# A change to a kernel

A Trainium2 kernel in raw Bass. Each change is traced through the code before it is run; then its result is given, and at the end why.

## The inputs

From the reference program:

~~~python
D_MODEL = 1024
BATCH = 1
SEQ = 1024
DEPTH = 1
DEC_BATCH = 8
DEC_SEQ = 4
PAST_LEN = 512
PAGE_SIZE = 128
NSA_HEADS = 8
NSA_KV_HEADS = 2
NSA_GROUP = NSA_HEADS // NSA_KV_HEADS
NSA_HEAD_DIM = 64
NSA_WIDTH = NSA_HEADS * NSA_HEAD_DIM
NSA_KV_WIDTH = NSA_KV_HEADS * NSA_HEAD_DIM
CMP_BLOCK = 32
CMP_STRIDE = 16
CMP_HIDDEN = 2 * NSA_HEAD_DIM
SEL_BLOCK = 64
SEL_TOPN = 16
WINDOW = 512
GLA_HEADS = 4
GLA_KEY_WIDTH = D_MODEL // 2
GLA_VAL_WIDTH = D_MODEL
GLA_DK = GLA_KEY_WIDTH // GLA_HEADS
GLA_DV = GLA_VAL_WIDTH // GLA_HEADS
GLA_GATE_RANK = 16
GLA_GATE_TAU = 16.0
GLA_CHUNK = 32
Q_BLOCK = 128
NORM_EPS = 1e-6
NEG_INF = -1e30
TINY = 1e-30
FORCE_BONUS = 1e4
IN_SIZES = (NSA_WIDTH, 6 * NSA_KV_WIDTH, 3 * NSA_HEADS, NSA_WIDTH, GLA_KEY_WIDTH, GLA_KEY_WIDTH, GLA_VAL_WIDTH, GLA_GATE_RANK, GLA_VAL_WIDTH, 2 * D_MODEL)
D_IN = NSA_WIDTH * 2 + 6 * NSA_KV_WIDTH + 3 * NSA_HEADS + 2 * GLA_KEY_WIDTH + 2 * GLA_VAL_WIDTH + GLA_GATE_RANK + 2 * D_MODEL
~~~

The reference program's inputs, by name, type and shape:

~~~text
x_prompt: float32 [1, 1024, 1024]
x_sample: float32 [8, 4, 1024]
cache_k_cmp: float32 [1, 40, 128, 2, 64]
cache_v_cmp: float32 [1, 40, 128, 2, 64]
cache_k_slc: float32 [1, 40, 128, 2, 64]
cache_v_slc: float32 [1, 40, 128, 2, 64]
cache_k_win: float32 [1, 8, 512, 2, 64]
cache_v_win: float32 [1, 8, 512, 2, 64]
state_gla: float32 [1, 8, 4, 128, 256]
page_table: int32 [8, 4]
norm_g: float32 [1, 1024]
w_in: float32 [1, 1024, 6952]
phi_k_pe: float32 [1, 32, 64]
phi_k_w1: float32 [1, 2048, 128]
phi_k_w2: float32 [1, 128, 64]
phi_v_pe: float32 [1, 32, 64]
phi_v_w1: float32 [1, 2048, 128]
phi_v_w2: float32 [1, 128, 64]
gla_alpha_up: float32 [1, 16, 512]
gla_alpha_b: float32 [1, 512]
gla_norm_g: float32 [1, 256]
w_branch_a: float32 [1, 512, 1024]
w_branch_b: float32 [1, 1024, 1024]
w_out: float32 [1, 1024, 1024]
final_norm_g: float32 [1024]
~~~

## The kernel

This version passes the check below. Parts that the changes do not touch are left out, as marked.

~~~python
from contextlib import ExitStack
import concourse.bass as bass
from concourse import mybir
F32 = mybir.dt.float32
FR = mybir.dt.float32r
I32 = mybir.dt.int32
ALU = mybir.AluOpType
ACT = mybir.ActivationFunctionType
AX = mybir.AxisListType.X
P = 128
D = 1024
KT = D // P
# ... lines 13 to 36 left out
def hybrid_step(nc, a, outs):
# ... lines 38 to 46 left out
    lasting |= {"w_loaded0", "w_loaded1", "w_loaded2", "w_high", "w_low", "f_done", "u_done", "f_act", "f_dve"}
    def sem(name):
        if name not in sem_names:
            sem_names[name] = spare.pop() if spare else ctx.enter_context(
                nc.semaphore(name if stage == 0 else f"{name}_{stage}"))
        return sem_names[name]
# ... lines 53 to 59 left out
    def at(name, shape, offset, dt=F32):
# ... lines 61 to 68 left out
    with ctx:
        ps = ctx.enter_context(nc.psum_tensor("ps", [P, 8, 512], F32))
        ident = at("ident", [P, P], 0)
# ... lines 72 to 81 left out
        RING = HH + 67584
        raw = at("w_raw", [P, 2, KT * P], RING)
        wH = at("wH", [P, 2, KT * P], RING + 12288, FR)
# ... lines 85 to 100 left out
        pbase = small[:, 160:161].bitcast(I32)
# ... lines 102 to 129 left out
            return [(slice(0, P), HD * g, HD, vin[:, :, c0 + 256 * g + HD * r:c0 + 256 * g + HD * r + HD])
                    for g in range(G)]
        class Tile:
            def __init__(self, kind, i, parts, kt=KT, m=P, thirds=(0, 1, 2)):
                self.kind, self.i, self.parts, self.kt, self.m, self.thirds = kind, i, parts, kt, m, thirds
        tiles = [Tile("key", j, w_cols(w_in, C_KV + P * c)) for j, c in enumerate((0, 1, 2, 4, 3, 5))]
        NKEY = len(tiles)
        tiles += [Tile("q", r, w_pair(C_Q, r)) for r in range(R)]
        tiles += [Tile("ga", 0, [(slice(0, P), 0, HD, vin[:, :, C_GATE:C_GATE + HD]),
                                 (slice(0, P), HD, RANK, vin[:, :, C_AL:C_AL + RANK])], m=HD + RANK)]
        FIRST = len(tiles)
        for h in range(GH):
            tiles += [Tile("gq", h, w_cols(w_in, C_QG + P * h)), Tile("gk", h, w_cols(w_in, C_KG + P * h))]
            tiles += [Tile("gv", 2 * h + j, w_cols(w_in, C_VG + P * (2 * h + j))) for j in range(2)]
        tiles += [Tile("za", r, w_pair(C_ZA, r)) for r in range(R)]
        tiles += [Tile("zb", f, w_cols(w_in, C_ZB + P * f)) for f in range(KT)]
        tiles += [Tile("ma", f, w_cols(w_in, C_MRG + P * f)) for f in range(KT)]
        tiles += [Tile("mb", f, w_cols(w_in, C_MRG + D + P * f)) for f in range(KT)]
        spilled = {(t.kind, t.i): n for n, t in enumerate(tiles[FIRST:])}
        late = [("mb", KT - 1), ("gv", 0), ("gv", 1)]
        for h in range(1, GH):
            late += [("gq", h), ("gk", h), ("gv", 2 * h), ("gv", 2 * h + 1)]
        for kind, i in late:
            t = tiles[FIRST + spilled[kind, i]]
            t.thirds = (0, 1)
            tiles.append(Tile(kind, i, t.parts, thirds=(2,)))
        NT = len(tiles)
        todo = [(c, n) for c in range(FIRST, NT) for n in tiles[c].thirds]
        NLATE = len(late)
        def spill_of(kind, i):
            return p_spill[spilled[kind, i]]
        class Ring:
            def __init__(self, tiles, raw, wH, wL, nraw, whole, of=""):
                self.tiles, self.raw, self.wH, self.wL, self.nraw, self.whole, self.of = tiles, raw, wH, wL, nraw, whole, of
            def load(self, eng, c):
                if c >= self.nraw:
                    eng.wait_ge(sem(f"{self.of}w_low"), c - self.nraw + 1)
                self.start(eng, c)
            def start(self, eng, c):
                t = self.tiles[c]
                view = self.raw[:, c % self.nraw, 0:t.kt * t.m].rearrange("p (k c) -> p k c", c=t.m)
                for rows, col, n, src in t.parts:
                    eng.dma_start(view[rows, :, col:col + n], src).then_inc(sem(f"{self.of}w_loaded{c % self.nraw}"), 16)
            def loaded(self, eng, c):
                eng.wait_ge(sem(f"{self.of}w_loaded{c % self.nraw}"),
                            16 * sum(len(t.parts) for t in self.tiles[c % self.nraw:c + 1:self.nraw]))
            def high(self, act, c):
                self.loaded(act, c)
                if c >= 2:
                    self.tile_done(act, c - 2)
                    act.wait_ge(sem(f"{self.of}w_low"), c - 1)
                n = self.tiles[c].kt * self.tiles[c].m
                nc.scalar.activation(self.wH[:, c % 2, 0:n], self.raw[:, c % self.nraw, 0:n], ACT.Copy)\
                    .then_inc(sem(f"{self.of}w_high"), 1)
            def low(self, dve, c):
                dve.wait_ge(sem(f"{self.of}w_high"), c + 1)
                if c >= 2:
                    self.tile_done(dve, c - 2)
                n = self.tiles[c].kt * self.tiles[c].m
                nc.vector.tensor_tensor(self.wL[:, c % 2, 0:n], self.raw[:, c % self.nraw, 0:n],
                                        self.wH[:, c % 2, 0:n].bitcast(F32), ALU.subtract).then_inc(sem(f"{self.of}w_low"), 1)
            def tile_done(self, eng, c):
                if c < self.whole:
                    eng.wait_ge(sem(f"{self.of}f_done"), c + 1)
                else:
                    eng.wait_ge(sem("u_done"), sum(len(t.thirds) for t in self.tiles[self.whole:c + 1]))
            def products_of(self, kind, c, n, bank, xH, xL, start, stop):
                t = self.tiles[c]
                w = self.wL if kind == "rest of w" else self.wH
                x = xL if kind == "rest of x" else xH
                for k in range(t.kt):
                    mm = nc.tensor.matmul(ps[0:t.m, bank, 0:NF], w[:, c % 2, t.m * k:t.m * k + t.m], x[n][:, k, :],
                                          start=start and k == 0, stop=stop and k == t.kt - 1)
                return mm
            def products(self, c, n, bank, xH, xL, k0=0, k1=KT):
                t = self.tiles[c]
                for k in range(k0, min(k1, t.kt)):
                    for i, (w, x) in enumerate(((self.wH, xH), (self.wH, xL), (self.wL, xH))):
                        mm = nc.tensor.matmul(ps[0:t.m, bank, 0:NF], w[:, c % 2, t.m * k:t.m * k + t.m],
                                              x[n][:, k, :], start=(k == 0 and i == 0),
# ... lines 210 to 215 stand in the diff
        kcT = at("kcT", [P, 2, TOK], REST + 34560)
        vT = at("vT", [P, 2, TOK], REST + 43008)
        x_all = at("x_all", [P, TILES, D], REST + 51456)
        ktok = at("ktok", [P, TILES, 512], REST + 51456)
        NSTG = 5
        stg = at("stg", [P, NSTG, NF], REST + 89248)
        junk1 = at("junk1", [P, D], REST + 92416)
        grow1 = at("grow1", [1, D], REST + 101152)
        NPG = 4
        pages = at("pages", [P, NPG, 512], REST + 101152)
        kc = at("kc", [P, R, G, 64], REST + 81600)
        vc = at("vc", [P, P], REST + 83648)
        kcs = at("kcs", [P, DB, NCS], REST + 84160)
        vcs = at("vcs", [NCS, DB, P], REST + 85152)
        def fm_tile(j):
            return (kcT[:, 0, :], kcT[:, 1, :], kT[:, 0, :], kT[:, 1, :], vT[:, 0, :], vT[:, 1, :])[j]
        def gather_cmp(pool, n):
            if n >= NPG:
                pool.wait_ge(sem("pT_done"), n - NPG + 1)
            src = a[("cache_k_cmp", "cache_v_cmp")[n // DB]].rearrange("o n (s j) g d -> (o n s) (j g d)", j=4)
            pool.indirect_dma_start(pages[:, n % NPG, :], None, src,
                                    bass.IndirectOffsetOnAxis(ap=idx[:, n % DB:n % DB + 1], axis=0))\
                .then_inc(sem(f"page_loaded{n % NPG}"), 16)
        w1 = at("w1", [P, 16, P], REST + 43008)
        w1L = at("w1L", [P, 16, P], REST + 43008, FR)
        w1H = [at("w1Ha", [P, 8, P], RING + 8192, FR), at("w1Hb", [P, 8, P], REST + 96288, FR)]
        bsumw = at("bsumw", [P, P], REST + 79040)
        ones = small[:, 56:57]
        def load_w1(eng, kv):
            eng.dma_start(w1[:, :, :], a[("phi_k_w1", "phi_v_w1")[kv]][0].rearrange("(s p) c -> p s c", p=P))\
                .then_inc(sem("w1_loaded"), 16)
        def w1_high(act, kv):
            act.wait_ge(sem("w1_loaded"), 16 * (kv + 1))
            for j in range(2):
                nc.scalar.activation(w1H[j][:, :, :], w1[:, 8 * j:8 * j + 8, :], ACT.Copy).then_inc(sem("w1_high"), 1)
        def bias_rows(dve, link, kv):
            dve.wait_ge(sem("w1_loaded"), 16 * (kv + 1))
            if kv == 1:
                dve.wait_ge(sem("hid_done"), 1)
            for s in range(16):
                col = pe2[:, kv, s:s + 1]
                if s == 0:
                    ins = nc.vector.tensor_scalar(bsumw[:, :], w1[:, s, :], col, None, ALU.mult)
                else:
                    ins = nc.vector.scalar_tensor_tensor(out=bsumw[:, :], in0=w1[:, s, :], scalar=col, in1=bsumw[:, :],
                                                         op0=ALU.mult, op1=ALU.add)
                link(ins)
            dve.sem_inc(sem("bias_rows"), 1)
        def w1_low(dve, kv):
            for j in range(2):
                dve.wait_ge(sem("w1_high"), 2 * kv + j + 1)
                nc.vector.tensor_tensor(w1L[:, 8 * j:8 * j + 8, :], w1[:, 8 * j:8 * j + 8, :],
                                        w1H[j][:, :, :].bitcast(F32), ALU.subtract).then_inc(sem("w1_low"), 1)
        NU = 3 * NP
        NE = NU - NLATE
        unit = {"pe": 0, "act": 0, "dve": 0, "sp": 0}
        def unit_of(u):
            c, n = todo[u]
            return c, n, tiles[c], 3 - u % 2 if u < NE else 2
        def gated_before(u):
            return sum(unit_of(v)[2].kind in ("za", "zb") for v in range(u))
        def unit_out(eng, u):
            if unit_of(u)[2].kind in ("za", "zb"):
                eng.wait_ge(sem("f_dve"), gated_before(u + 1))
            else:
                eng.wait_ge(sem("f_act"), u + 1)
        def slot_stored(eng, u):
            if u >= NSTG:
                eng.wait_ge(sem(f"p_stored{u % NSTG}"), 16 * (u // NSTG))
        def units(name, count):
            first = unit[name]
            unit[name] = min(NU, first + count)
            return range(first, unit[name])
        made = {"act": FIRST + 2, "dve": FIRST + 2}
        def tiles_by(u):
            c, n, t, bank = unit_of(u)
            return min(NT, c + 2 + (n == t.thirds[-1]))
        def rounded_weights(act, u):
            while made["act"] < tiles_by(u):
                ring.high(act, made["act"])
                made["act"] += 1
        def weight_rests(dve, u):
            while made["dve"] < tiles_by(u):
                ring.low(dve, made["dve"])
                made["dve"] += 1
        def pe_units(pe, count=1):
            for u in units("pe", count):
                c, n, t, bank = unit_of(u)
                if n == t.thirds[0]:
                    pe.wait_ge(sem("w_low"), c + 1)
                if u >= 2:
                    unit_out(pe, u - 2)
                if u >= NE:
                    unit_out(pe, u - 1)
                ring.products(c, n, bank, hH, hL).then_inc(sem("u_done"), 1)
        def act_units(act, count=1, weights=True):
            for u in units("act", count):
                c, n, t, bank = unit_of(u)
                act.wait_ge(sem("u_done"), u + 1)
                slot_stored(act, u)
                func = ACT.Sigmoid if t.kind in ("za", "zb", "ma", "mb") else ACT.Copy
                nc.scalar.activation(stg[:, u % NSTG, :], ps[:, bank, 0:NF], func,
                                     scale=DK ** -0.5 if t.kind == "gq" else 1.0).then_inc(sem("f_act"), 1)
                if weights:
                    rounded_weights(act, u)
        def dve_units(dve, count=1, weights=True):
            for u in units("dve", count):
                c, n, t, bank = unit_of(u)
                if t.kind in ("za", "zb"):
                    dve.wait_ge(sem("f_act"), u + 1)
                    z, x = stg[:, u % NSTG, :], ps[:, bank, 0:NF]
                    if t.kind == "za":
                        ins = nc.vector.tensor_tensor(z, x, z, ALU.mult)
                    else:
                        ins = nc.vector.scalar_tensor_tensor(out=z, in0=x, scalar=gn_col[:, t.i % 2:t.i % 2 + 1], in1=z,
                                                             op0=ALU.mult, op1=ALU.mult)
                    ins.then_inc(sem("f_dve"), 1)
                if weights:
                    weight_rests(dve, u)
        def sp_units(sp, count=1):
            for u in units("sp", count):
                c, n, t, bank = unit_of(u)
                if n == t.thirds[0] and c + 3 < NT:
                    ring.load(sp, c + 3)
                unit_out(sp, u)
                sp.dma_start(spill_of(t.kind, t.i)[:, NF * n:NF * n + NF], stg[:, u % NSTG, :])\
                    .then_inc(sem(f"p_stored{u % NSTG}"), 16)
        norm_groups = tuple((t, t + 1) for t in range(PT - 1)) + ((PT - 1, TILES),)
        x_bank = (0, 2, 6, 6, 1, 6, 6, 6, 2)
        nth_turned = {t: n for n, t in enumerate((0, 1, 2, 3, 4, 5, 6, 8, 7), 1)}
        def xT_of(t):
            if t == PT:
                return ps[:, x_bank[t], 0:KT * ST].rearrange("p (k c) -> p k c", c=ST)
            return ps[:, x_bank[t]:x_bank[t] + 2, :].rearrange("p b (k c) -> p (b k) c", c=P)
        def keys_turned(c):
            return range(TILES)[2 * (c - NKEY):2 * (c - NKEY) + 2] if c >= NKEY else range(0)
        joined = ExitStack()
        block = joined.enter_context(nc.Block())
        @block.tensor
        def _(pe):
            def turn_x(t):
                n = rows_of(t)
                pe.wait_ge(sem("xn_ready"), t + 1)
                if x_needs[t]:
                    pe.wait_ge(sem("h_low"), x_needs[t])
                for k in range(KT):
                    mm = nc.tensor.transpose(xT_of(t)[:, k, 0:n], x_all[0:n, t, P * k:P * k + P], ident[0:n, 0:n])
                mm.then_inc(sem("xT_done"), 1)
            x_needs = (0, 0, 0, 3, 2, 4, 6, 7, 5)
            def tile(c):
                if c >= 1:
                    pe.wait_ge(sem("w_low"), c + 1)
                if c >= 2:
                    pe.wait_ge(sem("t_act"), c - 1)
                for n in range(3):
                    mm = ring.products(c, n, 3 * (c % 2) + n, hH, hL)
                    if n < 2:
                        for t in keys_turned(c)[n:n + 1]:
                            turn_keys(t)
                mm.then_inc(sem("f_done"), 1)
            def spread_g():
                pe.wait_ge(sem("ng_loaded"), 16)
                for j in range(2):
                    mm = nc.tensor.matmul(ps[:, 4 + j, :], tri[0:1, :], grow1[:, 512 * j:512 * j + 512],
                                          start=True, stop=True)
                mm.then_inc(sem("ng_spread"), 1)
            def first_tiles():
# ... lines 383 to 391 stand in the diff
                pe.wait_ge(sem("w_low"), 1)
                part("rest of w", 0, 0)
                pe.wait_ge(sem("h_low"), 3)
                part("rest of x", 0, 0, stop=True)
                turn_x(3)
                pe.wait_ge(sem("w_high"), 2)
                part("high", 1, 0, start=True)
                turn_x(4)
                pe.wait_ge(sem("w_low"), 2)
                part("rest of w", 1, 0)
                turn_x(5)
                part("rest of x", 1, 0, stop=True)
                pe.wait_ge(sem("h_high"), 6)
                pe.wait_ge(sem("h_low"), 5)
                part("high", 0, 1, start=True)
                part("rest of w", 0, 1)
                pe.wait_ge(sem("h_low"), 6)
                turn_x(6)
                part("rest of x", 0, 1, stop=True)
                pe.wait_ge(sem("xn_ready"), TILES)
                part("high", 1, 1, start=True)
                turn_x(8)
                turn_x(7)
                part("rest of w", 1, 1)
                part("rest of x", 1, 1, stop=True)
                pe.wait_ge(sem("h_low"), TILES)
                ring.products(0, 2, 2, hH, hL).then_inc(sem("f_done"), 1)
                ring.products(1, 2, 5, hH, hL).then_inc(sem("f_done"), 1)
            def turn_keys(t):
                n = rows_of(t)
                if t == 0:
                    pe.wait_ge(sem("t_act"), NKEY)
                if t >= 1:
                    pe.wait_ge(sem("ktok_copied"), t)
                    pe.wait_ge(sem("v_copied"), t)
                for j in range(6):
                    mm = nc.tensor.transpose(ps[0:n, 6 + j // 4, P * (j % 4):P * (j % 4) + P],
                                             fm_tile(j)[:, P * t:P * t + n], ident[:, :])
                mm.then_inc(sem("tok_done"), 1)
            def turn_gates():
                for t in range(TILES):
                    n = rows_of(t)
                    mm = nc.tensor.transpose(ps[0:n, 7, 24 * t:24 * t + 24], gaT[0:24, P * t:P * t + n],
                                             ident[0:24, 0:24])
                mm.then_inc(sem("gate_done"), 1)
            pe.wait_ge(sem("consts"), 3)
            first_tiles()
            for c in range(2, FIRST):
                tile(c)
            pe.wait_ge(sem("t_act"), FIRST - 1)
            pe_units(pe)
            pe.wait_ge(sem("t_act"), FIRST)
            turn_gates()
            pe.wait_ge(sem("ga_low"), 1)
            pe_units(pe, 8)
        @block.gpsimd
        def _(pool):
            pool.memset(ssq, 1.0).then_inc(sem("consts"), 1)
            pool.memset(eps_col, EPS).then_inc(sem("eps_set"), 1)
            for m in (ident, tri):
                pool.memset(m[:, :], 0.0 if m is ident else 1.0).then_inc(sem("consts0"), 1)
            pool.wait_ge(sem("consts0"), 2)
            pool.affine_select(out=ident[:, :], in_=ident[:, :], compare_op=ALU.not_equal, fill=1.0,
                               base=0, pattern=[[-1, P]], channel_multiplier=1).then_inc(sem("consts"), 1)
            pool.affine_select(out=tri[:, :], in_=tri[:, :], compare_op=ALU.is_ge, fill=0.0,
                               base=0, pattern=[[1, P]], channel_multiplier=-1).then_inc(sem("consts"), 1)
            for r in range(R):
                for g in range(G):
                    pool.memset(slope[:, G * r + g:G * r + g + 1], slope_of(r, g)).then_inc(sem("slopes"), 1)
            pool.wait_ge(sem("slopes"), H)
            for g in range(G):
                for r in range(R):
                    pool.memset(qs_col[HD * g:HD * g + HD, r:r + 1], -HD ** -0.5 / slope_of(r, g))\
                        .then_inc(sem("qscales"), 1)
                pool.wait_ge(sem("qscales"), R * (g + 1))
            for q in range(4):
                pool.iota(pbase[32 * q:32 * q + 32, :], pattern=[[0, 1]], base=0,
# ... lines 469 to 474 stand in the diff
            pool.dma_start(gn_col, a["gla_norm_g"].rearrange("o (k p) -> p (o k)", p=P),
                           allow_slow_non_contiguous=True).then_inc(sem("vectors"), 16)
            for v, name in enumerate(("phi_k_pe", "phi_v_pe")):
                for par in range(2):
                    pool.dma_start(pe2[HD * par:HD * par + HD, v, :],
                                   a[name][0].rearrange("(s q) d -> q d s", q=2)[par],
                                   allow_slow_non_contiguous=True).then_inc(sem("vectors"), 16)
            pool.dma_start(pt_all, a["page_table"].rearrange("b g -> (b g)").unsqueeze(0)
                           .to_broadcast([P, DB * NPAGES])).then_inc(sem("table"), 16)
            pool.wait_ge(sem("gS_zero"), 1)
            pool.wait_ge(sem("idx_ready"), 1)
            for n in range(NPG):
                gather_cmp(pool, n)
        @block.vector
        def _(dve):
            link = linker(dve, "dve_link")
            g_rows = ps[:, 4:6, :].rearrange("p b c -> p (b c)")
            def normed(i):
                t0, t1 = norm_groups[i]
                dve.wait_ge(sem("sd_ready"), i + 1)
                link(nc.vector.reciprocal(rstd[:, t0:t1], rstd[:, t0:t1]))
                if i == 0:
                    dve.wait_ge(sem("ng_spread"), 1)
                for t in range(t0, t1):
                    n = rows_of(t)
                    x = x_all[0:n, t, :]
                    nc.vector.scalar_tensor_tensor(out=x, in0=x, scalar=rstd[0:n, t:t + 1], in1=g_rows[0:n, :],
                                                   op0=ALU.mult, op1=ALU.mult).then_inc(sem("xn_ready"), 1)
            def low_of_h(t):
                dve.wait_ge(sem("h_high"), nth_turned[t])
                for x, c, w, off in pieces(t):
                    ins = nc.vector.tensor_tensor(hL[x][:, :, c:c + w], xT_of(t)[:, :, off:off + w],
                                                  hH[x][:, :, c:c + w].bitcast(F32), ALU.subtract)
                ins.then_inc(sem("h_low"), 1)
            normed(0)
# ... lines 510 to 515 stand in the diff
            normed(3)
            ring.low(dve, 1)
            normed(4)
            normed(5)
            low_of_h(3)
            low_of_h(4)
            low_of_h(5)
            normed(6)
            normed(7)
            low_of_h(6)
            low_of_h(8)
            low_of_h(7)
            dve.wait_ge(sem("table"), 16)
            dve.wait_ge(sem("pbase"), 4)
            for q in range(NPAGES):
                rr = slice(32 * q, 32 * q + 32)
                link(nc.vector.tensor_scalar(
                    idx[rr, :], pt_all[rr, :].rearrange("p (b g) -> p b g", g=NPAGES)[:, :, q],
                    32, None, ALU.mult))
                link(nc.vector.tensor_tensor(idx[rr, :], idx[rr, :], pbase[rr, :].to_broadcast([32, DB]), ALU.add))
            dve.sem_inc(sem("idx_ready"), 1)
            for c in range(FIRST):
                for t in keys_turned(c):
                    n = rows_of(t)
                    dve.wait_ge(sem("tok_done"), t + 1)
                    nc.vector.tensor_copy(ktok[0:n, t, :], ps[0:n, 6, :]).then_inc(sem("ktok_copied"), 1)
                ring.low(dve, c + 2)
            dve.wait_ge(sem("gS_zero"), 1)
            dve.wait_ge(sem("t_act"), FIRST)
            b = 3 * ((FIRST - 1) % 2)
            nc.vector.tensor_tensor(split3(gS[96:112, :]), ps[64:80, b:b + 3, 0:NF],
                                    split3(gS[64:80, :].bitcast(F32)), ALU.subtract).then_inc(sem("ga_low"), 1)
            dve.wait_ge(sem("vectors"), 16 * 6)
            link(nc.vector.memset(ones, 1.0))
            dve_units(dve, 5)
            bias_rows(dve, link, 0)
            w1_low(dve, 0)
            dve_units(dve, 4)
        @block.scalar
        def _(act):
            def squares(i):
                for t in range(*norm_groups[i]):
                    n = rows_of(t)
                    act.wait_ge(sem(f"x_loaded{t}"), 16)
                    if t >= 1:
                        act.wait_ge(sem("squares"), t)
                    nc.scalar.activation(junk1[0:n, 0:D], x_all[0:n, t, :], ACT.Square,
                                         accum_out=ssq[0:n, t:t + 1]).then_inc(sem("squares"), 1)
            def root(i):
                t0, t1 = norm_groups[i]
                act.wait_ge(sem("squares"), t1)
                nc.scalar.activation(rstd[:, t0:t1], ssq[:, t0:t1], ACT.Sqrt, bias=eps_col, scale=1.0 / D)\
                    .then_inc(sem("sd_ready"), 1)
            def high_of_h(t):
                act.wait_ge(sem("xT_done"), nth_turned[t])
                for x, c, w, off in pieces(t):
                    ins = nc.scalar.activation(hH[x][:, :, c:c + w], xT_of(t)[:, :, off:off + w], ACT.Copy)
                ins.then_inc(sem("h_high"), 1)
            act.dma_start(grow1[:, :], a["norm_g"]).then_inc(sem("ng_loaded"), 16)
            act.wait_ge(sem("consts"), 1)
            act.wait_ge(sem("eps_set"), 1)
            nc.scalar.activation(rstd[:, TILES - 1:TILES], ssq[:, 0:1], ACT.Sqrt).then_inc(sem("table_ready"), 1)
            act.wait_ge(sem("table_ready"), 1)
            for i in range(3):
# ... lines 580 to 586 stand in the diff
            root(3)
            ring.high(act, 1)
            squares(4)
            root(4)
            squares(5)
            root(5)
            high_of_h(3)
            high_of_h(4)
            squares(6)
            root(6)
            high_of_h(5)
            squares(7)
            root(7)
            high_of_h(6)
            high_of_h(8)
            high_of_h(7)
            act.wait_ge(sem("qscales"), H)
            act.wait_ge(sem("gS_zero"), 1)
            for c in range(FIRST):
                for t in keys_turned(c):
                    n = rows_of(t)
                    act.wait_ge(sem("tok_done"), t + 1)
                    nc.scalar.activation(vtok[0:n, t, :], ps[0:n, 7, 0:256], ACT.Copy).then_inc(sem("v_copied"), 1)
                ring.high(act, c + 2)
                t = tiles[c]
                act.wait_ge(sem("f_done"), c + 1)
                if t.kind == "ga":
                    nc.scalar.activation(split3(gS[64:80, :]), ps[64:80, 3 * (c % 2):3 * (c % 2) + 3, 0:NF], ACT.Copy)\
                        .then_inc(sem("ga_high"), 1)
                    nc.scalar.activation(split3(gaT[:, :]), banks(c % 2, 32), ACT.Copy).then_inc(sem("t_act"), 1)
                    continue
                if t.kind == "q":
                    dst, scale = qT[:, t.i, :], qs_col[:, t.i:t.i + 1]
                else:
                    dst, scale = fm_tile(t.i), 1.0
                nc.scalar.activation(split3(dst), banks(c % 2, t.m), ACT.Copy, scale=scale).then_inc(sem("t_act"), 1)
            act_units(act)
            act.wait_ge(sem("gate_done"), 1)
            nc.scalar.activation(gate[:, 0:PT, :], ps[:, 7, 0:24 * PT].rearrange("p (t c) -> p t c", c=24),
                                 ACT.Sigmoid).then_inc(sem("gate_ready"), 1)
            nc.scalar.activation(gate[0:ST, PT, :], ps[0:ST, 7, 24 * PT:24 * PT + 24], ACT.Sigmoid)\
                .then_inc(sem("gate_ready"), 1)
            act_units(act, 4)
            w1_high(act, 0)
            act_units(act, 4)
        @block.sync
        def _(sp):
            def load_x(t):
                src = a["x_prompt"][0, P * t:P * t + P, :] if t < PT else \
                    a["x_sample"].rearrange("b s d -> (b s) d")
                sp.dma_start(x_all[0:rows_of(t), t, :], src).then_inc(sem(f"x_loaded{t}"), 16)
            load_x(0)
            load_x(1)
            load_x(2)
            ring.load(sp, 0)
            load_x(3)
            load_x(4)
            ring.load(sp, 1)
            for t in range(5, TILES):
                load_x(t)
            ring.load(sp, 2)
            def store_tokens():
                for j, (pd, sd) in enumerate(((p_kc, s_kc), (p_vc, s_vc), (p_ks, s_ks), (p_kw, s_kw),
                                              (p_vs, s_vs), (p_vw, s_vw))):
                    src, col = (ktok, P * j) if j < 4 else (vtok, P * (j - 4))
                    win = j in (3, 5)
                    t0 = PT - WIN // P if win else 0
                    name = "ktok_stored" if j < 4 else "stored"
                    store(sp, pd[0, 0].rearrange("(t p) g d -> p t (g d)", p=P), src[:, t0:PT, col:col + P], name)
                    if not win:
                        store(sp, sd[0].rearrange("b s g d -> (b s) (g d)"), src[0:ST, PT, col:col + P], name)
                    else:
                        for b in range(DB):
                            store(sp, sd[0, b, WIN - DS:WIN].rearrange("s g d -> s (g d)"),
                                  src[DS * b:DS * b + DS, PT, col:col + P], name)
            for c in range(FIRST):
                ring.load(sp, c + 3)
                if c == 3:
                    for src, dst in ((a["cache_k_win"], s_kw), (a["cache_v_win"], s_vw)):
                        store(sp, dst[0, :, 0:WIN - DS].rearrange("b s g d -> b (s g d)"),
# ... lines 667 to 685 left out
        def _(pe):
            def turn(st):
                for n in range(NB * st, NB * st + NB):
# ... lines 689 to 692 left out
                    for j in range(4):
                        mm = nc.tensor.transpose(ps[:, turn_bank(n, j % 2), P * (j // 2):P * (j // 2) + P],
                                                 pages[:, n % NPG, P * j:P * j + P], ident[:, :])
# ... lines 696 to 698 left out
            def hidden(st):
# ... lines 700 to 707 left out
                for s in range(16):
                    wH, wL = w1H[s // 8][:, s % 8, :], w1L[:, s, :]
                    c0 = ROW * (4 * (s % 2) + s // 2 % 4) + s // 8
                    for i, (w, x) in enumerate(((wH, xH), (wH, xL), (wL, xH))):
# ... lines 712 to 886 left out
        def _(act):
            copy = lambda dst, src: nc.scalar.activation(dst, src, ACT.Copy)
# ... lines 889 to 937 left out
            nc.scalar.activation(gS[0:16, :], gS[64:80, :].bitcast(F32), ACT.Copy).then_inc(sem("gS_ready"), 1)
# ... lines 939 to 1059 left out
        S = at("S", [P, 3, DV], 146112)
# ... lines 1061 to 1129 left out
        def wo_high(act, j):
            act.wait_ge(wo_sem(j), 16 if j in (5, 6) else 16 * min(j + 1, 6))
            nc.scalar.activation(woH[j // 4][:, :, P * (j % 4):P * (j % 4) + P],
                                 wo_raw(j).rearrange("p (k c) -> p k c", c=P), ACT.Copy).then_inc(sem("wo_high"), 1)
# ... lines 1134 to 1194 left out
        def turn_tails(pe, h, j):
            pe.wait_ge(sem("tails_ready"), h + 1)
            for t in range(4 * j, 4 * j + 4):
                mm = nc.tensor.transpose(ps[:, 2 + j, P * (t % 4):P * (t % 4) + P], W4[h % 2][:, t, :], ident[:, :])
# ... lines 1199 to 1202 left out
        def turn_v(pe, h, p):
# ... lines 1204 to 1214 left out
            for f in range(2):
                if j < 4:
                    for t in range(2 * j, 2 * j + 2):
                        c0 = DV * (t % 2) + P * f
                        mm = nc.tensor.transpose(ps[:, bank, c0:c0 + P], gv_of(h)[:, f, P * t:P * t + P], ident[:, :])
                else:
                    for x in range(4):
                        mm = nc.tensor.matmul(ps[32 * x:32 * x + ST, bank, P * f:P * f + P], gv_of(h)[:, f, SEQ:TOK],
                                              ident[:, :], start=True, stop=True)
# ... lines 1224 to 1310 left out
        def turned(act, h, p):
# ... lines 1312 to 1315 left out
            if j < 4:
                ins = nc.scalar.activation(vh[h % 2][:, 2 * j:2 * j + 2, :],
                                           ps[:, bank, :].rearrange("p (t c) -> p t c", t=2), ACT.Copy)
            else:
                ins = nc.scalar.activation(vh[h % 2][:, PT, :], ps[:, bank, 0:DV], ACT.Copy)
            ins.then_inc(sem("gv_copied"), 1)
        def tail_keys(act, h, j):
            act.wait_ge(sem("w4_done"), 2 * h + j + 1)
            nc.scalar.activation(kt[h % 2][:, 512 * j:512 * j + 512], ps[:, 2 + j, :], ACT.Copy)\
# ... lines 1325 to 1401 left out
        def _(pe):
# ... lines 1403 to 1409 left out
            def cmp_turn(i):
# ... lines 1411 to 1413 left out
                for r in range(R):
                    mm = nc.tensor.transpose(ps[:, 4 + i % 2, P * r:P * r + P], cP[:, i % 2, P * r:P * r + P],
                                             ident[:, :])
# ... lines 1417 to 1454 left out
            def transposes(m):
# ... lines 1456 to 1459 left out
                for g in range(G):
# ... lines 1461 to 1463 left out
                    for n, c, w, f in cuts[m]:
                        for k in range(w):
                            b = spot[n] + c + k
                            mm = nc.tensor.transpose(ps[:, 4 + g, P * (f + k):P * (f + k) + P],
                                                     sP[:, g, P * b:P * b + P], ident[:, :])
# ... lines 1469 to 1507 left out
            def turn_probs(u):
                pe.wait_ge(sem("z_probs"), u + 1)
                if ZU[u][1] == 2:
                    nc.tensor.transpose(ps[0:NCS, 3, 0:P], zPc[:, ZU[u][0], :], ident[:, :]).then_inc(sem("zPT_done"), 1)
                    return
                for j in range(3):
                    nc.tensor.transpose(ps[:, 3, P * j:P * j + P], zS[:, P * j:P * j + P], ident[:, :])
                nc.tensor.transpose(ps[0:ST, 3, 3 * P:4 * P], zS[:, PAST:NK], ident[:, :]).then_inc(sem("zPa_done"), 1)
            def turn_rest():
                nc.tensor.transpose(ps[:, 3, 0:P], zS[:, 3 * P:4 * P], ident[:, :]).then_inc(sem("zPT_done"), 1)
# ... lines 1518 to 1538 left out
            def turn_page(c):
# ... lines 1540 to 1542 left out
                for j in range(4):
                    mm = nc.tensor.transpose(ps[:, 3, P * j:P * j + P], kp[c % 3][:, P * j:P * j + P], ident[:, :])
# ... lines 1545 to 1697 left out
        def _(dve):
# ... lines 1699 to 1861 left out
            own = bass.AP(ident[:, :].tensor, ident[:, :].offset, [ident[:, :].ap[0], [16, 2], [36, 4], [1, DS]])
# ... lines 1863 to 1953 left out
        def _(act):
            copy = lambda dst, src: nc.scalar.activation(dst, src, ACT.Copy)
# ... lines 1956 to 2119 left out
        def _(pe):
            def core(h):
# ... lines 2122 to 2160 left out
                if last:
                    pe.wait_ge(sem("oN_loaded"), 32 * DB)
                    for r in range(R):
                        mm = nc.tensor.transpose(ps[:, 1, ST * r:ST * r + ST], oN[:, P * r:P * r + P],
                                                 ident[0:ST, 0:ST])
# ... lines 2166 to 2193 left out
                for x in range(4):
                    nc.tensor.matmul(ps[32 * x:32 * x + ST, 3, 0:P], kt[i][:, SEQ:TOK], ident[:, :], start=True, stop=True)
# ... lines 2196 to 2221 left out
            def turn(p):
# ... lines 2223 to 2228 left out
                for t in range(4 * j, min(4 * j + 4, TILES)):
                    n = rows_of(t)
                    mm = nc.tensor.transpose(ps[:, 6 + p % 2, P * (t % 4):P * (t % 4) + n],
                                             og[0:n, t, P * f:P * f + P], ident[0:n, 0:n])
# ... lines 2233 to 2557 left out
        def _(act):
# ... lines 2559 to 2567 left out
            def output(h, t):
                act.wait_ge(sem("go_done"), ncore * h + t + 1)
                nc.scalar.activation(og[:, t, DV * h:DV * h + DV], ps[:, 6 + t % 2, 0:DV], ACT.Copy)\
# ... lines 2571 to 2578 left out
            def o_high(r):
                act.wait_ge(sem("o_gated"), r + 1)
                act.wait_ge(sem("oS_gated"), r + 1)
                nc.scalar.activation(oH[:, r, :], oF[:, r, :], ACT.Copy).then_inc(sem("o_high"), 1)
            def sample_output(h):
# ... lines 2584 to 2586 left out
                nc.scalar.activation(ogs[:, h % 2, :], ps[:, 6, :], ACT.Copy).then_inc(sem("go_copied"), 1)
# ... lines 2588 to 2590 left out
            for h in range(GH):
# ... lines 2592 to 2608 left out
                for t in range(PT):
# ... lines 2610 to 2616 left out
                    if not next1 and t >= 2:
# ... lines 2618 to 2621 left out
                        elif t == 7:
                            mring.high(act, 0)
                            mring.high(act, 1)
# ... lines 2625 to 2636 left out
            for h in range(GH):
                nc.scalar.activation(ogv[0:ST, PT, h, :], ogv[0:ST, PT, h, :], ACT.Copy,
                                     scale=grv[0:ST, PT, h:h + 1]).then_inc(sem("sample_normed"), 1)
            for c in range(KT):
                for f in turns[c]:
                    act.wait_ge(sem("og_cut"), 3 * f + 3)
                    nc.scalar.activation(ogH[:, f, :], z_of("zb", f)[:, :], ACT.Copy).then_inc(sem("og_high"), 1)
                mring.high(act, c + 2)
            for f in range(KT):
                if f + 2 < KT:
                    mring.high(act, KT + f + 2)
# ... lines 2648 to 2655 left out
                nc.scalar.activation(mixH[:, f, :], z_of("mb", f)[:, :], ACT.Copy).then_inc(sem("mix_high"), 1)
            act.wait_ge(sem("mix_high"), KT)
            act.wait_ge(sem("ogT_done"), 3 * KT)
            nc.scalar.activation(mixS[:, :, ST:2 * ST], mixH[:, :, SEQ:TOK].bitcast(F32), ACT.Copy)\
# ... lines 2660 to 2671 left out
            for n, t in enumerate(order):
                if t == PT:
# ... lines 2674 to 2676 left out
                    nc.scalar.activation(ysum[:, :], ps[ST:2 * ST, b:b + 2, :].rearrange("p a c -> p (a c)"), ACT.Copy)\
# ... lines 2678 to 2814 left out
~~~

## The check

Each version is built for the chip and then run in the instruction-level simulator with its race detector on. The run must end, and the outputs must be finite and agree with the reference within bounds. A version can fail by a data race, a semaphore race, a deadlock, NaN or inf, wrong values, a read of memory that it has not written, or a refusal by the build. The simulator fills memory that was never written with NaN and refuses most reads of bytes that still belong to an earlier tile.

## Change 1, to the kernel above

~~~diff
--- before.py
+++ after.py
@@ -210,6 +210,7 @@
                                               stop=(k == t.kt - 1 and i == 2))
                 return mm
         ring = Ring(tiles, raw, wH, wL, 2, FIRST)
+        W0 = KT * P // 2
         qT = at("qT", [P, R, TOK], REST)
         kT = at("kT", [P, 2, TOK], REST + 16896)
         vtok = at("vtok", [P, TILES, 256], REST + 25344)
@@ -383,9 +384,12 @@
                 def part(kind, c, n, start=False, stop=False):
                     return ring.products_of(kind, c, n, 3 * c + n, hH, hL, start, stop)
                 spread_g()
+                for n in range(4):
+                    nc.tensor.transpose(ps[:, 7, P * n:P * n + P], ident[:, :], ident[:, :])
                 for t in range(3):
                     turn_x(t)
                 pe.wait_ge(sem("w_high"), 1)
+                pe.wait_ge(sem("w0_high"), 1)
                 pe.wait_ge(sem("h_high"), 3)
                 pe.wait_ge(sem("h_low"), 1)
                 part("high", 0, 0, start=True)
@@ -469,6 +473,9 @@
                           channel_multiplier=1).then_inc(sem("pbase"), 1)
                 pool.wait_ge(sem("pbase"), q + 1)
             pool.memset(gS[64:128, :].bitcast(F32), 0.0).then_inc(sem("gS_zero"), 1)
+            pool.wait_ge(sem("gS_zero"), 1)
+            ring.loaded(pool, 0)
+            nc.gpsimd.tensor_copy(wH[:, 0, W0:KT * P], raw[:, 0, W0:KT * P]).then_inc(sem("w0_high"), 1)
             pool.wait_ge(sem(f"x_loaded{TILES - 1}"), 16)
             pool.dma_start(ab_col, a["gla_alpha_b"].rearrange("o (k p) -> p (o k)", p=P),
                            allow_slow_non_contiguous=True).then_inc(sem("vectors"), 16)
@@ -510,6 +517,7 @@
             normed(1)
             normed(2)
             low_of_h(0)
+            dve.wait_ge(sem("w0_high"), 1)
             ring.low(dve, 0)
             low_of_h(1)
             low_of_h(2)
@@ -580,7 +588,8 @@
                 squares(i)
                 root(i)
             high_of_h(0)
-            ring.high(act, 0)
+            ring.loaded(act, 0)
+            nc.scalar.activation(wH[:, 0, 0:W0], raw[:, 0, 0:W0], ACT.Copy).then_inc(sem("w_high"), 1)
             high_of_h(1)
             high_of_h(2)
             squares(3)
~~~

### Trace

1. The hunks in order.
 - `W0 = KT * P // 2`, which is 8·128/2 = 512.
 - PE: four transposes of `ident` into `ps[:, 7, ...]`, plus a wait `w0_high >= 1`.
 - Pool: a wait on `gS_zero`, `ring.loaded(pool, 0)`, then a copy of raw slot 0, columns 512..1023, to wH slot 0, incrementing `w0_high`.
 - DVE: wait `w0_high` before `ring.low(dve, 0)`.
 - ACT: `ring.high(act, 0)` becomes `ring.loaded(act, 0)` plus a copy of columns 0..511, incrementing `w_high`.

2. `W0` is read by the Pool and ACT blocks. For tile 0, kt = 8 and m = 128, so the old n was 1024. The halves 0:512 and 512:1024 cover it exactly.

3. Does PE write bank 7 while another engine uses it? `x_bank = (0, 2, 6, ...)`: `turn_x(0)` uses banks 0 and 1, `turn_x(1)` uses 2 and 3, `turn_x(2)` uses 6 and 7, and `spread_g` uses 4 and 5. The first reader of bank 7 is `high_of_h(2)`, which waits `xT_done >= 3`, incremented by the last transpose of `turn_x(2)`. The dummies are four 128-column writes, columns 0..511, and stay inside one 2 KiB bank. `turn_x(2)` overwrites all of bank 7 later on the same engine; the Trainium skill's PSUM page says matmuls complete in program order. No accumulation group is open there, so cleared has_written bits harm nothing.

4. Is `ident` written before those transposes? PE first does `pe.wait_ge(sem("consts"), 3)`. The three increments are the ssq memset and the two affine_selects on ident and tri, so 3 needs all of them. The operands are fp32 in SBUF, 128x128, with an fp32 PSUM output, the same form `turn_x` uses. They carry no increment, so `xT_done` still counts one per turn.

5. Can Pool read raw before its data lands? For c = 0, `tiles[0:1:2]` is tile 0 alone, so `ring.loaded` waits for the full 16 per part. SP's `ring.load(sp, 0)` has no wait. The next load into slot 0 is c = 2, which needs `w_low >= 1`. That comes from `ring.low(dve, 0)`, now placed behind `dve.wait_ge(sem("w0_high"), 1)`. Thus load 2 cannot add to `w_loaded0` early, nor overwrite raw under Pool's read.

6. Is Pool's copy legal? Both operands are SBUF, 128 partitions, 512 elements of 4 bytes; no PSUM is touched. wH is float32r, so the copy is a F32 to FR conversion where ACT did one before. Does GpSimd round as ACT does? The Trainium skill does not say. DVE computes `raw - wH` from the bytes actually stored, so the high and rest pair follows whatever rounding occurred. The destination carries the FR dtype that the matmul's operand has. This stays a small uncertainty, not a shown fault.

7. Readers of the Pool half. PE waits `w_high >= 1` and `w0_high >= 1` before `part("high", 0, 0, start=True)`, its first use of wH slot 0. The later tile-0 parts follow in PE order. DVE waits `w0_high` and then, inside `low`, `w_high >= 1`, before reading all 1024 columns. Both halves are covered on both engines.

8. The next writer of wH slot 0 is `ring.high(act, 2)`. It waits `f_done >= 1` and `w_low >= 1`; `f_done` follows all PE reads of tile 0, and `w_low` follows DVE's wait on `w0_high`. The overwrite is ordered behind Pool's write. The two initial halves are disjoint bytes.

9. Does ACT lose a wait? For c = 0 the branch `if c >= 2` was not taken, so only `loaded` and the activation were there; both remain. `w_high` still gets one increment, so `ring.high(act, 1)` brings it to 2, as `pe.wait_ge(sem("w_high"), 2)` expects.

10. Could the new waits close a cycle? Pool before the copy waits only on its own consts0, slopes, qscales, pbase and gS_zero counts and on the load. None needs PE, DVE or ACT. `gS_zero` is awaited after its own memset's increment. The remaining Pool work is only delayed. `w0_high` has one increment, so its waits are unambiguous. Reuse of its slot at a later stage lies in lines left out.

11. Memory: Pool may write wH earlier than ACT did. wH lies at RING + 12288, up to RING + 20480; raw ends at RING + 8192. The printed tenant there, `w1Ha`, ends at RING + 12288. No printed tile overlaps it at this time.

12. Weighing: no printed line leaves an access unordered. The riskiest new access is Pool's write of `wH[:, 0, W0:KT * P]`, closed by the `w0_high` waits in PE and DVE. What remains is the GpSimd float32r conversion and the semaphore count. The forecast is a pass.

Verdict before the run: it passes the check (chance of passing: 86 in 100).

### Result

The version passed the check. It also gave the right result on a Trainium2 chip.

## Why change 1 passed

A near version failed with a data race:

~~~text
RaceCondition: Serialization hazard (Pool instruction with Q7 core 0 writing SBUF partitions 64-79 then Pool instruction with Q7 core 4 writing SBUF partitions 64-79): the earlier instruction is Pool instruction #32 and engine Pool is only synchronized with Pool instructions through #31 when the current instruction issues; two Q7 cores both reading, or both writing, the same 16 SBUF partitions at the same time can corrupt data and hang the Pool engine (seen on trn2 hardware). Make the Pool engine wait for the earlier instruction's completion before it issues the current one.
Earlier instruction:
[cut]
~~~

From that version to this one:

~~~diff
--- before.py
+++ after.py
@@ -474,4 +474,5 @@
                 pool.wait_ge(sem("pbase"), q + 1)
             pool.memset(gS[64:128, :].bitcast(F32), 0.0).then_inc(sem("gS_zero"), 1)
+            pool.wait_ge(sem("gS_zero"), 1)
             ring.loaded(pool, 0)
             nc.gpsimd.tensor_copy(wH[:, 0, W0:KT * P], raw[:, 0, W0:KT * P]).then_inc(sem("w0_high"), 1)
~~~

The easiest place to break was Pool's own queue. `pool.memset(gS[64:128, :].bitcast(F32), 0.0)` starts at partition 64, so with cores counted from the operand's start, core 0 writes partitions 64-79. The added `tensor_copy` writes `wH[:, 0, W0:KT * P]` from partition 0, so there core 4 writes 64-79. The bytes differ, yet two cores write the same 16 partitions. `pool.wait_ge(sem("gS_zero"), 1)` holds the copy until the memset has completed.

The near version lacked only that line. Its message gives core 0, then core 4, on partitions 64-79, with Pool synchronized only through #31. The part shown does not name the pair, but the other printed Pool writes that start at partition 64, the `qs_col` memsets and the `pbase` iota, are each followed by a wait before the copy, so it is these two. `ring.loaded(pool, 0)` remained there and waits only for the weight load, so it proves nothing about the memset.

The deciding rule, that two cores writing the same 16 partitions at once is a hazard, comes from the message. The Trainium skill's GPSIMD page agrees that consecutive Pool instructions are no barrier between cores; its own measured case is a stale read.

Data use is ordered as well: PE and DVE wait `w0_high` before using the half that Pool writes.

The trace in hindsight. Steps 5, 7 and 8 close the data side: load, readers and next writer of wH slot 0. The deciding hazard was missed. Step 10 treats `gS_zero` only as a possible cycle, and step 12 ranks the `w0_high` waits as the closing lines; those do not order the copy behind the memset. 

The pass, on the chip too, settles step 6's doubt over GpSimd's float32r conversion for this result, and the `w0_high` slot reuse that step 10 left to unseen lines, as far as these runs show. Step 11's overlap claim was limited to printed tiles.

To carry over. When a compute instruction is added to the Pool queue, compare its start partition with that of the Pool instructions before it; if different Q7 cores then write the same 16 partitions, look for a wait on the earlier one's completion, even where the bytes differ.
